# A change to a kernel

A Trainium2 kernel in raw Bass. Each change is traced through the code before it is run; then its result is given, and at the end why.

## The inputs

From the reference program:

~~~python
D_MODEL = 2048
BATCH = 1
SEQ = 256
DEPTH = 1
HEAD_DIM = 128
LRU_BLOCKS = 6
LRU_BD = 128
LRU_W = LRU_BLOCKS * LRU_BD
LRU_C = 8.0
CONV_W = 4
SWA_HEADS = 6
SWA_W = SWA_HEADS * HEAD_DIM
DILATED_PATTERNS = ((128, 1), (512, 4), (2048, 16))
SB_HEADS = 4
SB_W = SB_HEADS * HEAD_DIM
MIX_W = LRU_W + SWA_W + SB_W
IN_W = 2 * LRU_W + 3 * SWA_W + 3 * SB_W
Q_BLOCK = 128
REL_BUCKETS = 32
REL_MAX_DIST = 2048
PEER_HEADS = 8
PEER_NKEYS = 128
PEER_EXPERTS = PEER_NKEYS * PEER_NKEYS
PEER_DQ = 256
PEER_TOPK = 16
TOK_BLOCK = 128
NEG_INF = -1e30
EPS = 1e-6
kernel_name = "hybrid_lru_dilated_stickbreak_peer_block"
_drawn_inputs = setup_inputs
def setup_inputs(seed: int = 0) -> dict:
    key = jax.random.key(seed)
    ks = jax.random.split(key, 24)
    D = D_MODEL
    f32 = jnp.float32
    def nrm(k, shape, s):
        return jax.random.normal(k, shape, f32) * s
    u = jax.random.uniform(ks[13], (DEPTH, LRU_W), f32, minval=0.9, maxval=0.999)
    sig = u ** (1.0 / LRU_C)
    lam = jnp.log(sig) - jnp.log1p(-sig)
    return {
        "x": nrm(ks[0], (BATCH, SEQ, D), 1.0),
        "c": nrm(ks[1], (BATCH, D), 1.0),
        "w_mod": nrm(ks[2], (DEPTH, D, 6 * D), 0.5 * D ** -0.5),
        "b_mod": nrm(ks[3], (DEPTH, 6 * D), 0.02),
        "norm_mix": 1.0 + nrm(ks[4], (DEPTH, D), 0.02),
        "norm_ffn": 1.0 + nrm(ks[5], (DEPTH, D), 0.02),
        "w_in": nrm(ks[6], (DEPTH, D, IN_W), D ** -0.5),
        "conv_w": nrm(ks[7], (DEPTH, CONV_W, LRU_W), CONV_W ** -0.5),
        "conv_b": nrm(ks[8], (DEPTH, LRU_W), 0.02),
        "lru_w_rec": nrm(ks[9], (DEPTH, LRU_BLOCKS, LRU_BD, LRU_BD), LRU_BD ** -0.5),
        "lru_b_rec": nrm(ks[10], (DEPTH, LRU_W), 0.02),
        "lru_w_in": nrm(ks[11], (DEPTH, LRU_BLOCKS, LRU_BD, LRU_BD), LRU_BD ** -0.5),
        "lru_b_in": nrm(ks[12], (DEPTH, LRU_W), 0.02),
        "lru_lambda": lam,
        "rel_bias": nrm(ks[14], (REL_BUCKETS, SWA_HEADS), 0.1),
        "gnorm_lru": 1.0 + nrm(ks[15], (DEPTH, LRU_W), 0.02),
        "gnorm_swa": 1.0 + nrm(ks[16], (DEPTH, SWA_W), 0.02),
        "gnorm_sb": 1.0 + nrm(ks[17], (DEPTH, SB_W), 0.02),
        "w_out": nrm(ks[18], (DEPTH, MIX_W, D), MIX_W ** -0.5),
        "peer_wq": nrm(ks[19], (DEPTH, D, PEER_HEADS * PEER_DQ), D ** -0.5),
        "peer_subkeys": nrm(ks[20], (DEPTH, PEER_HEADS, 2, PEER_NKEYS, PEER_DQ // 2), (PEER_DQ // 2) ** -0.5),
        "peer_u": nrm(ks[21], (DEPTH, PEER_EXPERTS, D), D ** -0.5),
        "peer_v": nrm(ks[22], (DEPTH, PEER_EXPERTS, D), 1.0),
        "final_norm": 1.0 + nrm(ks[23], (D,), 0.02),
    }
def setup_inputs(seed=0):
    import zlib
    import numpy as np
    out = dict(_drawn_inputs(seed))
    spreads = {}
    factors = {'norm_mix': 3.73,
     'conv_b': 2.819,
     'lru_b_rec': 31.574,
     'lru_b_in': 24.613,
     'rel_bias': 3.337,
     'gnorm_lru': 96.27,
     'gnorm_swa': 99.625,
     'gnorm_sb': 124.255,
     'final_norm': 23.201,
     'norm_ffn': 18.718}
    for name, (base, spread) in spreads.items():
        noise = np.random.default_rng([zlib.crc32(name.encode()), seed]).standard_normal(out[name].shape)
        drawn = base * np.exp(spread * noise) if base else spread * noise
        out[name] = jnp.asarray(drawn.astype(out[name].dtype))
    for name, factor in factors.items():
        out[name] = (out[name] * factor).astype(out[name].dtype)
    return out
~~~

## The kernel

This version passes the check below. Parts that the changes do not touch are left out, as marked.

~~~python
from contextlib import ExitStack
import concourse.bass as bass
import numpy as np
from concourse import mybir
P = 128
F32 = mybir.dt.float32
F32R = mybir.dt.float32r
I32 = mybir.dt.int32
U32 = mybir.dt.uint32
ALU = mybir.AluOpType
ACT = mybir.ActivationFunctionType
AX = mybir.AxisListType
T = 256
TT = T // P
D = 2048
KD = D // P
EPS = 1e-6
LRU_N, SWA_H, SB_H = 6, 6, 4
CONV_W = 4
LRU_C = 8.0
HEAD_SCALE = 128.0 ** -0.5
PATTERNS = ((128, 1), (512, 4), (2048, 16))
BUCKETS, MAX_DIST = 32, 2048
NEG_INF = -1e30
TAKEN = -3.0e38
PEER_H, TOPK = 8, 16
HC = 2 * PEER_H
NB = 128
XA, QC, KC, VC, QB, KB, VB, GA, NZ = 0, 6, 10, 14, 18, 24, 30, 36, 42
N_OUT = NZ
N_WQ = N_OUT + KD
N_U = N_WQ + KD
W_RING = 4
N_SLAB = KD
# ... lines 35 to 38 left out
M_ALL = M_G2 + KD
M_RING0 = 6
M_RING = 4
M_MID = 24
GB = 2
FIRST = 12
EARLY = 20
LAG = 24
NV = NB // GB
assert LAG % (4 * GB) == 0
TAILS = LAG // GB // 4
V_TAIL = NV - 4 * TAILS + 2
GT = 4
TQ = 4
TW = T // TQ
SPREADS = T // GT
HOT_RING = 4
PAR = {}
# ... lines 57 to 62 left out
N_PAR = _at
CST = {"ident": (0, P), "iota": (P, P)}
N_CST = 2 * P
MIX = {"after": (0, P), "strict": (P, T), "bar": (P + T, T), "times": (P + 2 * T, T)}
N_MIX = P + 3 * T
N_SHIFT = T + P
class Steps:
    def __init__(self, engine, sem):
        self.engine, self.sem, self.n = engine, sem, 0
    def did(self, ins):
        ins.then_inc(self.sem, 1)
        self.n += 1
        return self.n
    def settle(self, n=None):
        self.engine.wait_ge(self.sem, self.n if n is None else n)
def hybrid_block(nc, xT, par, cst, mixc, shifts, relb, wmod, wst, lruw, subk, vtab, rel_dram, gates_dram, res_dram, out):
    ctx = ExitStack()
    with ctx:
        def sem(name):
            return ctx.enter_context(nc.semaphore(name))
        base = (nc.sbuf_base + 31) // 32 * 32
        size = (nc.sbuf_usable_end - base) // 4 - 8
        ctx.enter_context(nc.sbuf_tensor("slab", [P, size], F32))
        def at(name, kb, shape, dt=F32):
            assert kb * 256 + int(np.prod(shape)) <= size, name
            return nc.alloc_sbuf_tensor_at(name, [P, *shape], dt, offset=base + int(kb * 1024))
        par_sb = at("par_sb", 0, [N_PAR])
        cst_sb = at("cst_sb", 1, [N_CST])
        ones = at("ones", 2, [P])
        small = at("small", 2.5, [256])
        modv = at("modv", 3.5, [6, KD])
        coef = at("coef", 4, [2, KD])
        ms = at("ms", 4.25, [3, T])
        rstd = at("rstd", 7.25, [3, T])
# ... lines 97 to 157 left out
        yacc = at("yacc", 173.5, [D])
        gring = at("gring", 181.5, [2, TQ, GB, TW])
        praw = at("praw", 185.5, [2, GB, T])
        plo = at("plo", 185.5, [2, GB, T], F32R)
        phi = at("phi", 189.5, [2, GB, T], F32R)
        act_u = at("act_u", 193.5, [LAG, T])
        y0 = at("y0", 141.5, [D])
        res2 = at("res2", 109.5, [KD, T])
        squares3 = at("squares3", 61.5, [KD, T])
        ps = ctx.enter_context(nc.psum_tensor("ps", [P, 8, 512], F32))
        def banks(b, *shape):
            n = int(np.prod(shape))
            flat = ps[:, b:b + (n + 511) // 512, :].rearrange("p a b -> p (a b)")[:, 0:n]
            names = "abcd"[:len(shape)]
            if len(shape) == 1:
                return flat
            return flat.rearrange(f"p ({' '.join(names)}) -> p {' '.join(names)}",
                                  **{names[i]: shape[i] for i in range(1, len(shape))})
# ... lines 176 to 184 left out
        ps_so = banks(2, SWA_H, T)
        ps_ssq = [banks(5, 2, T)[:, 0], banks(5, 2, T)[:, 1], banks(6, T)]
        ps_sc = [banks(2 + i, TT, P) for i in range(4)]
        ps_spread = [banks(4 + i, GT, P) for i in range(HOT_RING)]
        ps_y0 = [banks(2 + i, 512) for i in range(4)]
        ps_y1 = [banks(6, 512), banks(7, 512)]
        def pcol(name, i=0, n=None):
            a, w = PAR[name]
            return par_sb[:, a + i:a + i + (w - i if n is None else n)]
        def mixcol(name, i=0):
            a, w = MIX[name]
            return mix_sb[:, a + i:a + w]
        ident, iota = cst_sb[:, 0:P], cst_sb[:, P:2 * P]
# ... lines 198 to 204 left out
        def mod_tile(m):
            if m < M_G1:
                slot = m % M_RING0
                return (mod_first[:, slot] if slot < 4 else mod_ring[slot - 4][:]), s_m0[slot], (m // M_RING0 + 1) * 16
            if m < M_G2:
                slot, turn = m % M_RING, (m - M_G1) // M_RING
            else:
                slot, turn = 2 + m % 2, (M_G2 - M_G1) // M_RING + (m - M_G2) // 2
            return mod_ring[slot][:], s_m[slot], (turn + 1) * 16
        def tile_of(tensor, i):
            return tensor[:, bass.ds(i, 1)].rearrange("p o t -> p (o t)")
# ... lines 216 to 226 left out
        s_sq, s_ssq, s_ms, s_root = sem("squared"), sem("square_sums"), sem("mean_squares"), sem("roots")
# ... lines 228 to 233 left out
        s_wmm, s_wev = sem("chunk_products"), sem("chunks_evacuated")
# ... lines 235 to 244 left out
        s_sqk = sem("x1_tiles_squared")
# ... lines 246 to 248 left out
        s_hot, s_gmm, s_gev = sem("one_hots"), sem("gates_spread"), sem("gates_staged")
        s_gst = [sem(f"gates_stored{q}") for q in range(TQ)]
        s_hhi, s_h1, s_h2 = sem("h_hi_tiles"), sem("h1_tiles"), sem("h2_tiles")
        s_whi, s_wlo, s_vhi, s_vlo = sem("w_hi_ready"), sem("w_lo_ready"), sem("v_hi_ready"), sem("v_lo_ready")
        s_pm, s_phi, s_plo = sem("weights_ready"), sem("weights_hi_ready"), sem("weights_lo_ready")
        s_y0mm, s_vmm, s_yadd = sem("y0_group_products"), sem("y1_products"), sem("y1_added")
        s_y0e, s_yt, s_x2, s_o, s_st = (sem("y0_evacuated"), sem("y_transposed"), sem("x2_tiles"), sem("out_tiles"),
                                        sem("out_stored"))
        block = ctx.enter_context(nc.Block())
        def stretch(engine, n0, n1, body, per=4):
            if n1 - n0 >= 2 * per:
                assert (n1 - n0) % per == 0
                with engine.Fori(0, (n1 - n0) // per) as i:
                    for j in range(per):
                        body((n0 + j) % per, i * per + (n0 + j), i, n0 + j)
            else:
                for n in range(n0, n1):
                    body(n % per, n, 0, n)
        def turns(i, n, ring, per=4):
            return i * (per // ring) + (n // ring + 1)
        @block.sync
        def _(sp):
# ... lines 271 to 276 left out
            def load_mod(m):
                tile, loaded, _ = mod_tile(m)
                sp.dma_start(tile, wmod[m]).then_inc(loaded, 16)
            def load_w(slot, n):
                sp.dma_start(wraw[:, slot], wst[bass.ds(n, 1)].rearrange("o p k c -> (o p) k c")).then_inc(s_w[slot], 16)
# ... lines 282 to 303 left out
            for m in range(M_G1 + M_MID + 2, M_G2):
                sp.wait_ge(s_modacc, m - M_RING + 1)
                load_mod(m)
            sp.wait_ge(s_wev, N_WQ)
            sp.dma_start(res_dram, res[:]).then_inc(s_spill, 16)
            for m in range(M_G2, M_ALL):
                sp.wait_ge(s_modacc, m - 1)
                load_mod(m)
            def load_v(j, n):
                sp.dma_start(vraw[:, j], vtab[bass.ds(n, 1)].rearrange("o p d -> (o p) d")).then_inc(s_v[j], 16)
            def load_g(half, n):
                sp.dma_start(gring[:, half].rearrange("p q b t -> p q (b t)"),
                             gates_dram[:, :, bass.ds(n * GB, GB), :].rearrange("q a b t -> a q (b t)")).then_inc(s_g[half], 16)
            lead = LAG + W_RING
            for g in range(2):
# ... lines 319 to 325 left out
                for j in range(GB):
                    load_v(g * GB + j, g * GB + j)
            def next_group(half, n):
                sp.wait_ge(s_pm, n - 1)
                load_g(half, n)
                sp.wait_ge(s_vmm, n * 4 - 4)
                for j in range(GB):
                    load_v(half * GB + j, n * GB + j)
# ... lines 334 to 340 left out
            def load_tail(slot, n):
                sp.dma_start(wraw[:, slot].rearrange("p k c -> p (k c)"),
                             vtab[bass.ds(n, 1)].rearrange("o p d -> (o p) d")).then_inc(s_w[slot], 16)
# ... lines 344 to 349 left out
            with sp.Fori(0, TAILS - 1) as i:
                for g in range(2):
                    n = V_TAIL - 2 + g
                    sp.wait_ge(s_pm, i * 4 + (n + 1))
                    load_g(g, i * 4 + (n + 2))
                    sp.wait_ge(s_vmm, i * 16 + (n + 1) * 4)
                    for j in range(GB):
                        load_v(g * GB + j, i * (4 * GB) + ((n + 4) * GB + j))
                for g in range(2):
                    n = V_TAIL + g
                    sp.wait_ge(s_pm, i * 4 + (n + 1))
                    load_g(g, i * 4 + (n + 2))
                    sp.wait_ge(s_vmm, i * 16 + (n + 1) * 4)
                    for j in range(GB):
                        load_tail((N_U + NB + g * GB + j) % W_RING, i * (4 * GB) + ((n + 4) * GB + j))
            for g in range(2):
                sp.wait_ge(s_pm, NV - 3 + g)
                load_g(g, NV - 2 + g)
        @block.tensor
        def _(pe):
            mm = nc.tensor.matmul
            flip = nc.tensor.transpose
            def three(dst, hi, lo, src_hi, src_lo, first, last):
                mm(dst, hi, src_hi, start=first, stop=False)
                mm(dst, hi, src_lo, start=False, stop=False)
                return mm(dst, lo, src_hi, start=False, stop=last)
            def chunk(j, n, i, k, src=hid, between=None, tiles=None, free=None):
                pe.wait_ge(s_wev, n - 1 if free is None else free)
                pe.wait_ge(s_w[j], turns(i, k, W_RING) * 16)
                for kk in range(KD):
                    if tiles:
                        pe.wait_ge(tiles[0], kk + 1)
                    r = mm(ps_w[k % 2], wraw[:, j, kk, :], src[:, kk, :], start=(kk == 0), stop=(kk == KD - 1))
                    if kk == KD - 1:
                        r.then_inc(s_wmm, 1)
                    if between:
                        between(kk)
            def sum_squares(dst, sq, tiles):
                for i, kk in enumerate(tiles):
                    r = mm(dst, ones[:], sq[:, kk, :], start=(i == 0), stop=(i == len(tiles) - 1))
                r.then_inc(s_ssq, 1)
            pe.wait_ge(s_ones, 1)
            pe.wait_ge(s_diag, 1)
# ... lines 393 to 395 left out
            for kk in range(KD):
                if kk % 4 == 0:
                    pe.wait_ge(s_sq, kk // 4 + 1)
                r = mm(banks(7, T), ones[:], squares0[:, kk, :], start=(kk == 0), stop=(kk == KD - 1))
            r.then_inc(s_ssq, 1)
            pe.wait_ge(s_relw, 1)
            pe.wait_ge(s_csrow, 1)
# ... lines 403 to 405 left out
            pe.wait_ge(s_relrow, 1)
            pe.wait_ge(s_ms, 1)
            for kk in range(N_SLAB):
                pe.wait_ge(s_w[kk % W_RING], (kk // W_RING + 1) * 16)
# ... lines 410 to 418 left out
            def turn_values(first, rounds):
                for g, (z0, h0) in enumerate(rounds):
                    for i in range(4):
                        tt, h = first[g][i]
                        r = flip(ps_vt[g][:, i, :], z[:, z0 + h, tt * P:(tt + 1) * P], ident)
                    r.then_inc(s_vt, 1)
# ... lines 425 to 494 left out
            def x1_square(tile, n, first=False, last=False):
                pe.wait_ge(s_sqk, n)
                r = mm(ps_ssq[2], ones[:], sq_ring[:, tile % 4, :], start=first, stop=last, skip_group_check=True)
                return r
            def out_chunk(j, n, i, k):
                chunk(j, n, i, k, tiles=(s_y,) if k == N_OUT else None)
                if k > N_OUT:
                    r = x1_square((k - N_OUT - 1) % 4, n - N_OUT, first=(k == N_OUT + 1 and isinstance(n, int)))
                    r.then_inc(s_ssq, 1)
# ... lines 504 to 510 left out
            def scores(hc):
                pe.wait_ge(s_wev, N_WQ + hc + 1)
                if hc >= 4:
                    pe.wait_ge(s_scr, hc - 3)
                for tt in range(TT):
                    r = mm(ps_sc[hc % 4][:, tt, :], qry[:, hc % 4, tt * P:(tt + 1) * P], subk_sb[:, hc, :],
                           start=True, stop=True)
                r.then_inc(s_sc, 1)
# ... lines 519 to 522 left out
            def h2_chunk(j, n, i, k):
                chunk(j, n, i, k, src=h32)
# ... lines 525 to 534 left out
            pe.wait_ge(s_pkr, 2)
            def spread(r_, n, first=False):
                pe.wait_ge(s_hot, n + 1)
                if not first:
                    pe.wait_ge(s_gev, n - (HOT_RING - 1))
                for t in range(GT):
                    r = mm(ps_spread[r_][:, t, :], hot_a[:, r_, t, :], hot_b[:, r_, t, :], start=True, stop=True)
                r.then_inc(s_gmm, 1)
            per = SPREADS // (EARLY - FIRST)
            def chunk_and_spreads(j, n, i, k):
                def between(kk):
                    if (kk + 1) % (KD // per) == 0:
                        m = (k - N_U - FIRST) * per + kk // (KD // per)
                        spread(m % HOT_RING, i * (4 * per) + m, first=(m < HOT_RING and isinstance(n, int)))
                chunk(j, n, i, k, src=h32, between=between)
# ... lines 550 to 552 left out
            def u_block(j, n, i, k):
                if k == N_U + EARLY:
                    pe.wait_ge(s_h, KD)
                pe.wait_ge(s_wlo, n - (N_U + EARLY - 1))
                pe.wait_ge(s_wev, n - 1)
                for kk in range(KD):
                    r = three(ps_w[k % 2], whi[:, j, kk, :], wlo[:, j, kk, :], h_hi[:, kk, :], h_lo[:, kk, :],
                              kk == 0, kk == KD - 1)
                r.then_inc(s_wmm, 1)
            for n in range(N_U + EARLY, N_U + LAG):
                u_block(n % 4, n, 0, n)
            v_ring = [(vhi[b], vlo[:, b]) for b in range(2 * GB)]
            w_ring = [tuple(w[:, (N_U + NB + b) % W_RING].rearrange("p k c -> p (k c)") for w in (whi, wlo))
                      for b in range(W_RING)]
            def v_group(half_, n, split, blocks, first=False, last=False):
                pe.wait_ge(s_plo, n + 1)
                for j in range(GB):
                    pe.wait_ge(split[0], split[1] + (j + 1))
                    wh, wl = phi[:, half_, j, 0:P], plo[:, half_, j, 0:P]
                    for u in range(4):
                        vh, vl = (v[:, u * 512:(u + 1) * 512] for v in blocks[j])
                        mm(ps_y0[u], wh, vh, start=(first and j == 0), stop=False, skip_group_check=True)
                        mm(ps_y0[u], wh, vl, start=False, stop=False, skip_group_check=True)
                        r = mm(ps_y0[u], wl, vh, start=False, stop=(last and j == GB - 1), skip_group_check=True)
                if last:
                    r.then_inc(s_y0mm, 1)
                for u in range(4):
                    if not (first and u < 2):
                        pe.wait_ge(s_yadd, n * 4 + (u - 1))
                    for j in range(GB):
                        wh, wl = phi[:, half_, j, P:T], plo[:, half_, j, P:T]
                        vh, vl = (v[:, u * 512:(u + 1) * 512] for v in blocks[j])
                        mm(ps_y1[u % 2], wh, vh, start=(j == 0), stop=False)
                        mm(ps_y1[u % 2], wh, vl, start=False, stop=False)
                        r = mm(ps_y1[u % 2], wl, vh, start=False, stop=(j == GB - 1))
                    r.then_inc(s_vmm, 1)
            def from_v(g, n, m, **kw):
                v_group(g, n, (s_vlo, m * GB), v_ring[g * GB:g * GB + GB], **kw)
            def from_w(g, n, m, **kw):
                v_group(g, n, (s_wlo, m - (N_U + EARLY)), w_ring[g * GB:g * GB + GB], **kw)
            loops = (NB - LAG) // (2 * GB)
            for g in range(2):
# ... lines 595 to 598 left out
            with pe.Fori(1, loops) as i:
                for g in range(2):
                    for j in range(GB):
                        n = N_U + LAG + g * GB + j
                        u_block(n % 4, i * (2 * GB) + n, i, n)
                    from_v(g, i * 2 + g, i * 2 + g)
            def turn(i, last=False):
                for g in range(2):
                    from_v(g, i * 4 + (V_TAIL - 2 + g), i * 2 + (V_TAIL - 2 + g))
                for g in range(2):
                    from_w(g, i * 4 + (V_TAIL + g), i * (2 * GB) + (N_U + NB + g * GB), last=(last and g == 1))
            with pe.Fori(0, TAILS - 1) as i:
                turn(i)
            turn(TAILS - 1, last=True)
            pe.wait_ge(s_y0e, 4)
            pe.wait_ge(s_yadd, NV * 4)
            for kk in range(KD):
                if kk >= 4:
                    pe.wait_ge(s_x2, kk - 3)
                flip(banks(kk % 4, TT, P)[:, 0, :], y0[:, kk * P:(kk + 1) * P], ident)
                flip(banks(kk % 4, TT, P)[:, 1, :], yacc[:, kk * P:(kk + 1) * P], ident).then_inc(s_yt, 1)
            for kk in range(KD):
                pe.wait_ge(s_sqk, KD + kk + 1)
                r = mm(banks(7, T), ones[:], squares3[:, kk, :], start=(kk == 0), stop=(kk == KD - 1))
                r.then_inc(s_ssq, 1)
        @block.scalar
        def _(act):
            A = nc.scalar.activation
            own = Steps(act, s_act)
            act.wait_ge(s_par, 16)
            A(csil, pcol("c"), ACT.Exp, scale=-1.0).then_inc(s_silu_e, 1)
            own.did(A(tiny[0], pcol("lam"), ACT.Abs))
            own.settle()
            A(tiny[1], tiny[0], ACT.Exp, scale=-1.0).then_inc(s_lam, 1)
            for q in range(4):
                act.wait_ge(s_x[q], 16)
                A(squares0[:, 4 * q:4 * q + 4], x0[:, 4 * q:4 * q + 4], ACT.Square).then_inc(s_sq, 1)
            act.wait_ge(s_csps, 1)
            A(csil_row[:], ps_csil.rearrange("p k c -> p (k c)"), ACT.Copy).then_inc(s_csrow, 1)
            def root(n, m):
                act.wait_ge(s_ms, n)
                A(ms[:, 0:m, :], ms[:, 0:m, :], ACT.Sqrt).then_inc(s_root, 1)
            root(1, 1)
            act.wait_ge(s_relps, 1)
            A(rel_rows[:], ps[:, 0:SWA_H, 0:N_SHIFT], ACT.Copy).then_inc(s_relrow, 1)
            def load_w(slot, n):
                act.dma_start(wraw[:, slot], wst[bass.ds(n, 1)].rearrange("o p k c -> (o p) k c")).then_inc(s_w[slot], 16)
            def multiplied(j, n, i, k):
                act.wait_ge(s_wmm, n + 1)
                load_w(j, n + 4)
            for kk in range(KD):
# ... lines 650 to 653 left out
                A(hid[:, kk, :], hid[:, kk, :], ACT.Identity, bias=modv[:, 0, kk:kk + 1],
                  scale=coef[:, 0, kk:kk + 1]).then_inc(s_h1, 1)
            for n in (N_SLAB - 3, N_SLAB - 2):
                multiplied(n % 4, n, 0, n)
            for n in range(N_SLAB):
                if n < N_SLAB - 2:
                    act.wait_ge(s_acc, n // 2 + 1)
                elif n == N_SLAB - 2:
                    multiplied((N_SLAB - 1) % 4, N_SLAB - 1, 0, N_SLAB - 1)
                A(z[:, n], ps_acc[n], ACT.Copy).then_inc(s_wev, 1)
            def evac(j, n, i, k):
                multiplied(j, n, i, k)
                A(tile_of(z, n if k < GA else n - GA), ps_w[k % 2], ACT.Copy).then_inc(s_wev, 1)
            stretch(act, 16, 18, evac)
            def values(first, m):
                for g in range(m):
                    act.wait_ge(s_vt, first + g + 1)
                    if first == 0:
                        A(vs[:, g, SWA_H:], ps_vt[g], ACT.Copy).then_inc(s_vev, 1)
                    elif g == 0:
                        A(vs[:, 0, 0:4], ps_vt[0], ACT.Copy).then_inc(s_vev, 1)
                    elif g == 1:
                        own.did(A(vs[:, 0, 4:6], ps_vt[1][:, 0:2], ACT.Copy))
                        A(vs[:, 1, 0:2], ps_vt[1][:, 2:4], ACT.Copy).then_inc(s_vev, 1)
                    else:
                        A(vs[:, 1, 2:6], ps_vt[2], ACT.Copy).then_inc(s_vev, 1)
# ... lines 680 to 737 left out
            def square_tile(j, n, i, k):
                multiplied(j, n, i, k)
                act.wait_ge(s_wev, n + 1)
                if not (isinstance(n, int) and n < N_OUT + 4):
                    act.wait_ge(s_ssq, n - (N_OUT + 4) + 1 + 4)
                A(sq_ring[:, (k - N_OUT) % 4, :], tile_of(res, n - N_OUT), ACT.Square).then_inc(s_sqk, 1)
# ... lines 744 to 753 left out
            def score_out(hc):
                act.wait_ge(s_sc, hc + 1)
                A(score[:, :, hc, :], ps_sc[hc % 4], ACT.Copy).then_inc(s_scr, 1)
# ... lines 757 to 763 left out
            def gelu(n, k, b):
                act.wait_ge(s_wmm, n + 1)
                A(tile_of(act_u, b % LAG), ps_w[k % 2], ACT.Gelu_apprx_tanh).then_inc(s_wev, 1)
            def early_gelu(b):
                n = N_U + b
                multiplied(n % 4, n, 0, n)
                gelu(n, n, b)
# ... lines 771 to 782 left out
            def w_hi(j, n, i, k):
                act.wait_ge(s_w[j], turns(i, k, W_RING) * 16)
                A(whi[:, j], wraw[:, j], ACT.Copy).then_inc(s_whi, 1)
# ... lines 786 to 802 left out
            def v_hi(b, i, m):
                act.wait_ge(s_v[b], i * 16 + (m + 1) * 16)
                A(vhi[b], vraw[:, b], ACT.Copy).then_inc(s_vhi, 1)
            def p_hi(half_, n):
                act.wait_ge(s_pm, n + 1)
                A(phi[:, half_], praw[:, half_], ACT.Copy).then_inc(s_phi, 1)
# ... lines 809 to 817 left out
            p_hi(0, 0)
            def ahead(g, i, u_next=True):
                n = i * 2 + g
                if u_next:
                    for j in range(GB):
                        k = N_U + LAG + GB + g * GB + j
                        w_hi(k % 4, 0, i, k)
                k = LAG + g * GB
                gelu(i * (2 * GB) + (N_U + k), k, i * (2 * GB) + k)
                for j in range(GB):
                    k = (g + 1) * GB + j
                    v_hi(k % 4, i, k // 4)
                p_hi(1 - g, n + 1)
                k = LAG + g * GB + 1
                gelu(i * (2 * GB) + (N_U + k), k, i * (2 * GB) + k)
# ... lines 833 to 838 left out
            def v_next(g, i, n, m):
                for j in range(GB):
                    v_hi(g * GB + j, i, m)
                p_hi(g, n)
            def w_next(g, i):
                for j in range(GB):
                    k = N_U + NB + g * GB + j
                    w_hi(k % 4, 0, i, k)
                p_hi(g, i * 4 + (V_TAIL + g))
# ... lines 848 to 853 left out
            v_next(1, 0, NV - 3, turn + TAILS - 1)
            w_next(0, TAILS - 1)
            w_next(1, TAILS - 1)
            act.wait_ge(s_y0mm, 1)
            for u in range(4):
                A(y0[:, u * 512:(u + 1) * 512], ps_y0[u], ACT.Copy).then_inc(s_y0e, 1)
            act.wait_ge(s_vmm, NV * 4)
            for kk in range(KD):
                act.wait_ge(s_x2, kk + 1)
                A(squares3[:, kk, :], res2[:, kk, :], ACT.Square).then_inc(s_sqk, 1)
            root(4, 1)
        @block.vector
        def _(dve):
            V = nc.vector
            own = Steps(dve, s_dve)
            def mean_root(srcs, sums, n, each=None):
                dve.wait_ge(s_ssq, sums)
                for i, (src, width) in enumerate(srcs):
                    r = V.tensor_scalar(ms[:, i, :], src, 1.0 / width, EPS, ALU.mult, ALU.add)
                    if i < len(srcs) - 1:
                        own.did(r)
                own.settle()
                r.then_inc(s_ms, 1)
                dve.wait_ge(s_root, n)
                for i in range(len(srcs)):
                    own.did(V.reciprocal(rstd[:, i, :], ms[:, i, :]))
                    if each:
                        own.settle()
                        each(i)
                own.settle()
            V.memset(ones[:], 1.0).then_inc(s_ones, 1)
            dve.wait_ge(s_silu_e, 1)
            own.did(V.tensor_scalar(csil, csil, 1.0, None, ALU.add)); own.settle()
# ... lines 887 to 889 left out
            V.tensor_tensor(diag[:], ident.unsqueeze(1).to_broadcast([P, KD, P]),
                            csil.unsqueeze(2).to_broadcast([P, KD, P]), ALU.mult).then_inc(s_diag, 1)
            own.did(V.tensor_scalar(scale1, pcol("b_mod", KD, KD), 1.0, None, ALU.add))
            def add_mods(m0, m1):
                for m in range(m0, m1):
                    tile, loaded, count = mod_tile(m)
                    dve.wait_ge(loaded, count)
                    V.scalar_tensor_tensor(tile, tile, 1.0, csil_row[:], ALU.mult, ALU.mult,
                                           accum_out=mod_sum[:, m:m + 1]).then_inc(s_modacc, 1)
            def part_done(part, m0):
                dve.wait_ge(s_modacc, m0 + KD)
                V.tensor_tensor(modv[:, part, :], mod_sum[:, m0:m0 + KD], pcol("b_mod", part * KD, KD),
                                ALU.add).then_inc(s_modv, 1)
            dve.wait_ge(s_lam, 1)
            e, s_, s2, acc = tiny[1], tiny[2], tiny[3], tiny[4]
# ... lines 905 to 931 left out
            def h_lower(hi, shift, base):
                for kk in range(KD):
                    dve.wait_ge(s_hhi, base + kk + 1)
                    V.scalar_tensor_tensor(h_lo[:, kk, :], hid[:, kk, :], modv[:, shift, kk:kk + 1],
                                           hi[:, kk, :].bitcast(F32), ALU.add, ALU.subtract).then_inc(s_h, 1)
# ... lines 937 to 959 left out
            def strict(w):
                return mixcol("strict")[:, 0:w].unsqueeze(1).to_broadcast([P, SB_H, w])
# ... lines 962 to 987 left out
            def swa_shift(i, l, src, width):
                dve.wait_ge(s_sl, i + 1)
                V.scalar_tensor_tensor(l[:], src, HEAD_SCALE, relbias[:, :, T - width:T], ALU.mult,
                                       ALU.add).then_inc(s_slr, 1)
                dve.wait_ge(s_slr, i + 1)
                top = stat[:, 8 * i:8 * i + SWA_H]
                own.did(V.tensor_reduce(top, l[:], AX.X, ALU.max)); own.settle()
                V.tensor_tensor(l[:], l[:], top.unsqueeze(2).to_broadcast([P, SWA_H, width]),
                                ALU.subtract).then_inc(s_sm, 1)
            def swa_probs(i, l, width):
                dve.wait_ge(s_se, i + 1)
                times = mixcol("times", T - width).unsqueeze(1).to_broadcast([P, SWA_H, width])
                own.did(V.tensor_tensor(l[:], l[:], times, ALU.mult)); own.settle()
                tot = stat[:, 16 + 8 * i:16 + 8 * i + SWA_H]
                own.did(V.tensor_reduce(tot, l[:], AX.X, ALU.add)); own.settle()
                own.did(V.reciprocal(tot, tot)); own.settle()
                V.tensor_tensor(l[:], l[:], tot.unsqueeze(2).to_broadcast([P, SWA_H, width]), ALU.mult).then_inc(s_sp, 1)
# ... lines 1005 to 1016 left out
            def y_tiles(mixer):
                for kk in range(*((0, 6), (6, 12), (12, 16))[mixer]):
                    src = hid[:, kk, :] if kk < 12 else yc[:, kk - 12, :]
                    V.scalar_tensor_tensor(hid[:, kk, :], src, pcol("gnorm", kk, 1), rstd[:, mixer, :], ALU.mult,
                                           ALU.mult).then_inc(s_y, 1)
            mean_root([(ps_ssq[0], 768), (ps_ssq[1], 768), (ps_ssq[2], 512)], 4, 2, y_tiles)
            def x1_tile(j, n, i, k):
                dve.wait_ge(s_wmm, n + 1)
                if k == N_OUT:
                    dve.wait_ge(s_res, 16)
                x_ = tile_of(res, n - N_OUT)
                V.scalar_tensor_tensor(x_, ps_w[k % 2], modv[:, 2, bass.ds(n - N_OUT, 1)], x_, ALU.mult,
                                       ALU.add).then_inc(s_wev, 1)
                m = M_G1 + M_MID + (k - N_OUT) * 3 // 2
                add_mods(m, M_G1 + M_MID + (k - N_OUT + 1) * 3 // 2)
# ... lines 1032 to 1066 left out
            for tt in range(TT):
# ... lines 1068 to 1093 left out
                own.did(V.reciprocal(tot, tot)); own.settle()
                V.tensor_tensor(gate, gate, tot.unsqueeze(2).to_broadcast(tri), ALU.mult).then_inc(s_pk, 1)
            dve.wait_ge(s_pkr, 2)
            def one_hots(r_, n, first=False):
                if not first:
                    dve.wait_ge(s_gmm, n - (HOT_RING - 1))
                V.tensor_tensor(hot_a[:, r_], iota.unsqueeze(1).to_broadcast([P, GT, P]),
                                picks[:, 0, bass.ds(n * GT, GT)].unsqueeze(2).to_broadcast([P, GT, P]), ALU.is_equal)
                for t in range(GT):
                    b, g = (picks[:, i, bass.ds(n * GT + t, 1)] for i in (1, 2))
                    r = V.tensor_scalar(hot_b[:, r_, t, :], iota, b, g, ALU.is_equal, ALU.mult)
                r.then_inc(s_hot, 1)
# ... lines 1106 to 1110 left out
            def w_lo(j, n):
                dve.wait_ge(s_whi, n - (N_U + EARLY - 1))
                V.tensor_tensor(wlo[:, j], wraw[:, j], whi[:, j].bitcast(F32), ALU.subtract).then_inc(s_wlo, 1)
            def v_lo(b, n):
                dve.wait_ge(s_vhi, n + 1)
                V.tensor_tensor(vlo[:, b], vraw[:, b], vhi[b].bitcast(F32), ALU.subtract).then_inc(s_vlo, 1)
            def p_mul(half_, n, first=False):
                dve.wait_ge(s_g[half_], (n - half_) * 8 + 16)
                for j in range(GB):
                    b = n * GB + j
                    r = V.tensor_tensor(praw[:, half_, j].rearrange("p (q t) -> p q t", q=TQ),
                                        tile_of(act_u, b % LAG).rearrange("p (q t) -> p q t", q=TQ),
                                        gring[:, half_, :, j, :], ALU.mult)
                r.then_inc(s_pm, 1)
            def p_lo(half_, n):
                dve.wait_ge(s_phi, n + 1)
                V.tensor_tensor(plo[:, half_], praw[:, half_], phi[:, half_].bitcast(F32),
                                ALU.subtract).then_inc(s_plo, 1)
# ... lines 1129 to 1131 left out
            for n in range(N_U + LAG, N_U + LAG + GB):
                w_lo(n % 4, n)
            dve.wait_ge(s_wev, N_U + GB)
            p_mul(0, 0)
            v_lo(0, 0)
            v_lo(1, 1)
            p_lo(0, 0)
            def add_y(n):
                for u in range(4):
                    dve.wait_ge(s_vmm, n * 4 + (u + 1))
                    y_ = yacc[:, u * 512:(u + 1) * 512]
                    if not isinstance(n, int) or n:
                        dve.wait_ge(s_yadd, n * 4 + (u - 3))
                    V.tensor_tensor(y_, y_, ps_y1[u % 2], ALU.add).then_inc(s_yadd, 1)
            def ahead(g, i, u_next=True, v_next=True):
                n = i * 2 + g
                if u_next:
                    for j in range(GB):
                        k = N_U + LAG + GB + g * GB + j
                        w_lo(k % 4, i * (2 * GB) + k)
                if v_next:
                    p_mul(1 - g, n + 1)
                    for j in range(GB):
                        k = (g + 1) * GB + j
                        v_lo(k % 4, i * (2 * GB) + k)
                    p_lo(1 - g, n + 1)
                add_y(n)
# ... lines 1159 to 1166 left out
            def v_next(g, n, m):
                p_mul(g, n)
                for j in range(GB):
                    v_lo(g * GB + j, m * GB + j)
                p_lo(g, n)
                add_y(n - 1)
            def w_next(g, n, m):
                p_mul(g, n)
                for j in range(GB):
                    w_lo((N_U + NB + g * GB + j) % 4, m + j)
                p_lo(g, n)
                add_y(n - 1)
            with dve.Fori(0, TAILS - 1) as i:
                v_next(1, i * 4 + (V_TAIL - 1), i * 2 + (V_TAIL - 1))
                for g in range(2):
                    w_next(g, i * 4 + (V_TAIL + g), i * 4 + (N_U + NB + g * GB))
                v_next(0, i * 4 + (V_TAIL + 2), i * 2 + V_TAIL)
            v_next(1, NV - 3, V_TAIL - 1 + 2 * (TAILS - 1))
            for g in range(2):
                w_next(g, NV - 2 + g, N_U + NB + 4 * (TAILS - 1) + g * GB)
            add_y(NV - 1)
            dve.wait_ge(s_back, 16)
            for kk in range(KD):
                dve.wait_ge(s_yt, kk + 1)
                V.scalar_tensor_tensor(res2[:, kk, :], banks(kk % 4, T), modv[:, 5, kk:kk + 1], res2[:, kk, :], ALU.mult,
                                       ALU.add).then_inc(s_x2, 1)
            mean_root([(banks(7, T), D)], 4 + 2 * KD, 4)
            for kk in range(KD):
                V.scalar_tensor_tensor(res2[:, kk, :], res2[:, kk, :], pcol("final_norm", kk, 1), rstd[:, 0, :],
                                       ALU.mult, ALU.mult).then_inc(s_o, 1)
        @block.gpsimd
        def _(pool):
            pool.wait_ge(s_relrow, 1)
            pool.dma_start(rel_dram.rearrange("h (p e) -> p h e", p=P), rel_rows[:]).then_inc(s_reld, 16)
            pool.wait_ge(s_reld, 16)
            pool.dma_start(relbias[:], rel_dram[:, P - 1:P - 1 + P * (N_SHIFT - 1)].rearrange(
                "h (p e) -> p h e", p=P)[:, :, 0:T]).then_inc(s_relt, 16)
            pool.wait_ge(s_spill, 16)
            pool.wait_ge(s_vmm, (NV - 2) * 4)
            pool.dma_start(res2[:], res_dram).then_inc(s_back, 16)
            for q in range(4):
                pool.wait_ge(s_o, 4 * q + 4)
                pool.dma_start(out[:, 4 * q:4 * q + 4], res2[:, 4 * q:4 * q + 4]).then_inc(s_st, 16)
            pool.wait_ge(s_st, 64)
def t5_bucket(dist):
    exact = BUCKETS // 2
    large = exact + (np.log(np.maximum(dist, 1) / exact) / np.log(MAX_DIST / exact) * (BUCKETS - exact)).astype(np.int32)
    return np.where(dist < exact, dist, np.minimum(large, BUCKETS - 1))
def constants():
    p = np.arange(P)[:, None]
    cst = np.zeros((P, N_CST + N_MIX), np.float32)
    def put(name, value):
        a, w = CST[name] if name in CST else (N_CST + MIX[name][0], MIX[name][1])
        cst[:, a:a + w] = value
# ... lines 1221 to 1231 left out
def kernel(x, c, w_mod, b_mod, norm_mix, norm_ffn, w_in, conv_w, conv_b, lru_w_rec, lru_b_rec, lru_w_in, lru_b_in,
# ... lines 1233 to 1236 left out
    A = np.asarray
    def cols(v):
        return A(v).reshape(-1, P).T
# ... lines 1240 to 1243 left out
    def chunks(w):
        return A(w).reshape(KD, P, -1, P).transpose(2, 1, 0, 3)
# ... lines 1246 to 1251 left out
    first = np.stack([wm[1], wm[0]], axis=1).reshape(2 * KD, P, D)
# ... lines 1253 to 1266 left out
    arrays = {k: np.ascontiguousarray(v) for k, v in arrays.items()}
    nc = bacc.Bacc("TRN2", target_bir_lowering=False, num_devices=1, dynamic_dma_scratch_size=4096)
    aps = {k: nc.dram_tensor(k, v.shape, mybir.dt.from_np(v.dtype), kind="ExternalInput").ap() for k, v in arrays.items()}
    gates = nc.dram_tensor("gates_dram", (TQ, P, NB, TW), F32, kind="Internal").ap()
    rel = nc.dram_tensor("rel_dram", (SWA_H, P * N_SHIFT), F32, kind="Internal").ap()
    kept = nc.dram_tensor("x1_dram", (P, KD, T), F32, kind="Internal").ap()
    out = nc.dram_tensor("out", (P, KD, T), F32, kind="ExternalOutput").ap()
    hybrid_block(nc, **aps, rel_dram=rel, gates_dram=gates, res_dram=kept, out=out)
    r = run_bass_kernel_spmd(nc, [arrays], core_ids=[0])
    y = r.results[0]["out"]
    return y.transpose(1, 0, 2).reshape(D, T).T.reshape(1, T, D)
~~~

## The check

Each version is built for the chip and then run in the instruction-level simulator with its race detector on. The run must end, and the outputs must be finite and agree with the reference within bounds. A version can fail by a data race, a semaphore race, a deadlock, NaN or inf, wrong values, a read of memory that it has not written, or a refusal by the build. The simulator fills memory that was never written with NaN and refuses most reads of bytes that still belong to an earlier tile.

## Change 1, to the kernel above

~~~diff
--- before.py
+++ after.py
@@ -164,6 +164,7 @@
         y0 = at("y0", 141.5, [D])
         res2 = at("res2", 109.5, [KD, T])
         squares3 = at("squares3", 61.5, [KD, T])
+        xs = at("xs", 45.5, [KD, T])
         ps = ctx.enter_context(nc.psum_tensor("ps", [P, 8, 512], F32))
         def banks(b, *shape):
             n = int(np.prod(shape))
@@ -188,6 +189,8 @@
         ps_spread = [banks(4 + i, GT, P) for i in range(HOT_RING)]
         ps_y0 = [banks(2 + i, 512) for i in range(4)]
         ps_y1 = [banks(6, 512), banks(7, 512)]
+        ps_end = ps_y1 + [banks(0, 512), banks(1, 512)]
+        ps_yt = banks(2, KD, P)
         def pcol(name, i=0, n=None):
             a, w = PAR[name]
             return par_sb[:, a + i:a + i + (w - i if n is None else n)]
@@ -252,8 +255,8 @@
         s_whi, s_wlo, s_vhi, s_vlo = sem("w_hi_ready"), sem("w_lo_ready"), sem("v_hi_ready"), sem("v_lo_ready")
         s_pm, s_phi, s_plo = sem("weights_ready"), sem("weights_hi_ready"), sem("weights_lo_ready")
         s_y0mm, s_vmm, s_yadd = sem("y0_group_products"), sem("y1_products"), sem("y1_added")
-        s_y0e, s_yt, s_x2, s_o, s_st = (sem("y0_evacuated"), sem("y_transposed"), sem("x2_tiles"), sem("out_tiles"),
-                                        sem("out_stored"))
+        s_y0e, s_yt, s_x2, s_xs, s_o, s_st = (sem("y0_evacuated"), sem("y_transposed"), sem("x2_quarters"), sem("x2_scaled"),
+                                              sem("out_quarters"), sem("out_stored"))
         block = ctx.enter_context(nc.Block())
         def stretch(engine, n0, n1, body, per=4):
             if n1 - n0 >= 2 * per:
@@ -365,6 +368,11 @@
             for g in range(2):
                 sp.wait_ge(s_pm, NV - 3 + g)
                 load_g(g, NV - 2 + g)
+            for half in range(TT):
+                for q in range(2):
+                    sp.wait_ge(s_o, 4 * half + 2 * q + 2)
+                    sp.dma_start(out[:, half, 8 * q:8 * q + 8], xs[:, 8 * q:8 * q + 8, half * P:(half + 1) * P]).then_inc(s_st, 16)
+            sp.wait_ge(s_st, 16 * 2 * TT)
         @block.tensor
         def _(pe):
             mm = nc.tensor.matmul
@@ -564,7 +572,7 @@
             v_ring = [(vhi[b], vlo[:, b]) for b in range(2 * GB)]
             w_ring = [tuple(w[:, (N_U + NB + b) % W_RING].rearrange("p k c -> p (k c)") for w in (whi, wlo))
                       for b in range(W_RING)]
-            def v_group(half_, n, split, blocks, first=False, last=False):
+            def first_half(half_, n, split, blocks, first=False, last=False):
                 pe.wait_ge(s_plo, n + 1)
                 for j in range(GB):
                     pe.wait_ge(split[0], split[1] + (j + 1))
@@ -576,16 +584,20 @@
                         r = mm(ps_y0[u], wl, vh, start=False, stop=(last and j == GB - 1), skip_group_check=True)
                 if last:
                     r.then_inc(s_y0mm, 1)
+            def second_half(half_, n, blocks, u, dst):
+                for j in range(GB):
+                    wh, wl = phi[:, half_, j, P:T], plo[:, half_, j, P:T]
+                    vh, vl = (v[:, u * 512:(u + 1) * 512] for v in blocks[j])
+                    mm(dst, wh, vh, start=(j == 0), stop=False)
+                    mm(dst, wh, vl, start=False, stop=False)
+                    r = mm(dst, wl, vh, start=False, stop=(j == GB - 1))
+                r.then_inc(s_vmm, 1)
+            def v_group(half_, n, split, blocks, first=False):
+                first_half(half_, n, split, blocks, first=first)
                 for u in range(4):
                     if not (first and u < 2):
                         pe.wait_ge(s_yadd, n * 4 + (u - 1))
-                    for j in range(GB):
-                        wh, wl = phi[:, half_, j, P:T], plo[:, half_, j, P:T]
-                        vh, vl = (v[:, u * 512:(u + 1) * 512] for v in blocks[j])
-                        mm(ps_y1[u % 2], wh, vh, start=(j == 0), stop=False)
-                        mm(ps_y1[u % 2], wh, vl, start=False, stop=False)
-                        r = mm(ps_y1[u % 2], wl, vh, start=False, stop=(j == GB - 1))
-                    r.then_inc(s_vmm, 1)
+                    second_half(half_, n, blocks, u, ps_y1[u % 2])
             def from_v(g, n, m, **kw):
                 v_group(g, n, (s_vlo, m * GB), v_ring[g * GB:g * GB + GB], **kw)
             def from_w(g, n, m, **kw):
@@ -602,24 +614,47 @@
                         n = N_U + LAG + g * GB + j
                         u_block(n % 4, i * (2 * GB) + n, i, n)
                     from_v(g, i * 2 + g, i * 2 + g)
-            def turn(i, last=False):
+            def turn_from_v(i):
                 for g in range(2):
                     from_v(g, i * 4 + (V_TAIL - 2 + g), i * 2 + (V_TAIL - 2 + g))
+            with pe.Fori(0, TAILS - 1) as i:
+                turn_from_v(i)
                 for g in range(2):
-                    from_w(g, i * 4 + (V_TAIL + g), i * (2 * GB) + (N_U + NB + g * GB), last=(last and g == 1))
-            with pe.Fori(0, TAILS - 1) as i:
-                turn(i)
-            turn(TAILS - 1, last=True)
+                    from_w(g, i * 4 + (V_TAIL + g), i * (2 * GB) + (N_U + NB + g * GB))
+            turn_from_v(TAILS - 1)
+            ends = [w_ring[g * GB:g * GB + GB] for g in range(2)]
+            for g in range(2):
+                m = (TAILS - 1) * (2 * GB) + (N_U + NB + g * GB)
+                first_half(g, NV - 2 + g, (s_wlo, m - (N_U + EARLY)), ends[g], last=(g == 1))
+            for u in range(4):
+                pe.wait_ge(s_yadd, (NV - 2) * 4 + (u - 1))
+                second_half(0, NV - 2, ends[0], u, ps_y1[u % 2])
             pe.wait_ge(s_y0e, 4)
-            pe.wait_ge(s_yadd, NV * 4)
             for kk in range(KD):
-                if kk >= 4:
-                    pe.wait_ge(s_x2, kk - 3)
-                flip(banks(kk % 4, TT, P)[:, 0, :], y0[:, kk * P:(kk + 1) * P], ident)
-                flip(banks(kk % 4, TT, P)[:, 1, :], yacc[:, kk * P:(kk + 1) * P], ident).then_inc(s_yt, 1)
-            for kk in range(KD):
-                pe.wait_ge(s_sqk, KD + kk + 1)
-                r = mm(banks(7, T), ones[:], squares3[:, kk, :], start=(kk == 0), stop=(kk == KD - 1))
+                r = flip(ps_yt[:, kk, :], y0[:, kk * P:(kk + 1) * P], ident)
+                if kk % 4 == 3:
+                    r.then_inc(s_yt, 1)
+            def turn_second(u):
+                pe.wait_ge(s_yadd, (NV - 1) * 4 + (u + 1))
+                pe.wait_ge(s_x2, u + 1)
+                for kk in range(4 * u, 4 * u + 4):
+                    r = flip(ps_yt[:, kk, :], yacc[:, kk * P:(kk + 1) * P], ident)
+                r.then_inc(s_yt, 1)
+            pe.wait_ge(s_wev, N_U + NB)
+            for u in range(4):
+                if u < 2:
+                    pe.wait_ge(s_yadd, (NV - 1) * 4 + (u - 1))
+                if u == 3:
+                    turn_second(0)
+                second_half(1, NV - 1, ends[1], u, ps_end[u])
+            for u in range(1, 4):
+                turn_second(u)
+            for half in range(TT):
+                for kk in range(KD):
+                    if kk % 4 == 0:
+                        pe.wait_ge(s_sqk, KD + 4 * half + kk // 4 + 1)
+                    r = mm(ps_y1[half][:, 0:P], ones[:], squares3[:, kk, half * P:(half + 1) * P], start=(kk == 0),
+                           stop=(kk == KD - 1))
                 r.then_inc(s_ssq, 1)
         @block.scalar
         def _(act):
@@ -857,11 +892,29 @@
             act.wait_ge(s_y0mm, 1)
             for u in range(4):
                 A(y0[:, u * 512:(u + 1) * 512], ps_y0[u], ACT.Copy).then_inc(s_y0e, 1)
-            act.wait_ge(s_vmm, NV * 4)
-            for kk in range(KD):
-                act.wait_ge(s_x2, kk + 1)
-                A(squares3[:, kk, :], res2[:, kk, :], ACT.Square).then_inc(s_sqk, 1)
-            root(4, 1)
+            def x2_square(half, u):
+                act.wait_ge(s_x2, 4 * half + u + 1)
+                A(squares3[:, 4 * u:4 * u + 4, half * P:(half + 1) * P], res2[:, 4 * u:4 * u + 4, half * P:(half + 1) * P],
+                  ACT.Square).then_inc(s_sqk, 1)
+            def x2_scale(half, u):
+                for kk in range(4 * u, 4 * u + 4):
+                    r = A(xs[:, kk, half * P:(half + 1) * P], res2[:, kk, half * P:(half + 1) * P], ACT.Copy,
+                          scale=pcol("final_norm", kk, 1))
+                r.then_inc(s_xs, 1)
+            for u in range(4):
+                x2_square(0, u)
+            x2_scale(0, 0)
+            x2_scale(0, 1)
+            for u in range(4):
+                x2_square(1, u)
+                if u < 2:
+                    x2_scale(0, 2 + u)
+            for half in range(TT):
+                act.wait_ge(s_ms, 4 + half)
+                A(ms[:, half, 0:P], ms[:, half, 0:P], ACT.Sqrt).then_inc(s_root, 1)
+                if half == 0:
+                    for u in range(4):
+                        x2_scale(1, u)
         @block.vector
         def _(dve):
             V = nc.vector
@@ -1136,13 +1189,15 @@
             v_lo(0, 0)
             v_lo(1, 1)
             p_lo(0, 0)
+            def add_sum(n, u, src):
+                dve.wait_ge(s_vmm, n * 4 + (u + 1))
+                y_ = yacc[:, u * 512:(u + 1) * 512]
+                if not isinstance(n, int) or n:
+                    dve.wait_ge(s_yadd, n * 4 + (u - 3))
+                V.tensor_tensor(y_, y_, src, ALU.add).then_inc(s_yadd, 1)
             def add_y(n):
                 for u in range(4):
-                    dve.wait_ge(s_vmm, n * 4 + (u + 1))
-                    y_ = yacc[:, u * 512:(u + 1) * 512]
-                    if not isinstance(n, int) or n:
-                        dve.wait_ge(s_yadd, n * 4 + (u - 3))
-                    V.tensor_tensor(y_, y_, ps_y1[u % 2], ALU.add).then_inc(s_yadd, 1)
+                    add_sum(n, u, ps_y1[u % 2])
             def ahead(g, i, u_next=True, v_next=True):
                 n = i * 2 + g
                 if u_next:
@@ -1184,16 +1239,30 @@
             v_next(1, NV - 3, V_TAIL - 1 + 2 * (TAILS - 1))
             for g in range(2):
                 w_next(g, NV - 2 + g, N_U + NB + 4 * (TAILS - 1) + g * GB)
-            add_y(NV - 1)
+            def x2_quarter(half, u):
+                dve.wait_ge(s_yt, 4 * half + u + 1)
+                for kk in range(4 * u, 4 * u + 4):
+                    x_ = res2[:, kk, half * P:(half + 1) * P]
+                    r = V.scalar_tensor_tensor(x_, ps_yt[:, kk, :], modv[:, 5, kk:kk + 1], x_, ALU.mult, ALU.add)
+                r.then_inc(s_x2, 1)
             dve.wait_ge(s_back, 16)
-            for kk in range(KD):
-                dve.wait_ge(s_yt, kk + 1)
-                V.scalar_tensor_tensor(res2[:, kk, :], banks(kk % 4, T), modv[:, 5, kk:kk + 1], res2[:, kk, :], ALU.mult,
-                                       ALU.add).then_inc(s_x2, 1)
-            mean_root([(banks(7, T), D)], 4 + 2 * KD, 4)
-            for kk in range(KD):
-                V.scalar_tensor_tensor(res2[:, kk, :], res2[:, kk, :], pcol("final_norm", kk, 1), rstd[:, 0, :],
-                                       ALU.mult, ALU.mult).then_inc(s_o, 1)
+            x2_quarter(0, 0)
+            for u in range(3):
+                x2_quarter(0, u + 1)
+                add_sum(NV - 1, u, ps_end[u])
+            x2_quarter(1, 0)
+            add_sum(NV - 1, 3, ps_end[3])
+            for u in range(1, 4):
+                x2_quarter(1, u)
+            for half in range(TT):
+                dve.wait_ge(s_ssq, 4 + KD + half + 1)
+                V.tensor_scalar(ms[:, half, 0:P], ps_y1[half][:, 0:P], 1.0 / D, EPS, ALU.mult, ALU.add).then_inc(s_ms, 1)
+                dve.wait_ge(s_root, 4 + half)
+                own.did(V.reciprocal(rstd[:, half, 0:P], ms[:, half, 0:P])); own.settle()
+                for u in range(4):
+                    dve.wait_ge(s_xs, 4 * half + u + 1)
+                    x_ = xs[:, 4 * u:4 * u + 4, half * P:(half + 1) * P]
+                    V.tensor_tensor(x_, x_, rstd[:, half:half + 1, 0:P].to_broadcast([P, 4, P]), ALU.mult).then_inc(s_o, 1)
         @block.gpsimd
         def _(pool):
             pool.wait_ge(s_relrow, 1)
@@ -1204,10 +1273,6 @@
             pool.wait_ge(s_spill, 16)
             pool.wait_ge(s_vmm, (NV - 2) * 4)
             pool.dma_start(res2[:], res_dram).then_inc(s_back, 16)
-            for q in range(4):
-                pool.wait_ge(s_o, 4 * q + 4)
-                pool.dma_start(out[:, 4 * q:4 * q + 4], res2[:, 4 * q:4 * q + 4]).then_inc(s_st, 16)
-            pool.wait_ge(s_st, 64)
 def t5_bucket(dist):
     exact = BUCKETS // 2
     large = exact + (np.log(np.maximum(dist, 1) / exact) / np.log(MAX_DIST / exact) * (BUCKETS - exact)).astype(np.int32)
@@ -1270,8 +1335,8 @@
     gates = nc.dram_tensor("gates_dram", (TQ, P, NB, TW), F32, kind="Internal").ap()
     rel = nc.dram_tensor("rel_dram", (SWA_H, P * N_SHIFT), F32, kind="Internal").ap()
     kept = nc.dram_tensor("x1_dram", (P, KD, T), F32, kind="Internal").ap()
-    out = nc.dram_tensor("out", (P, KD, T), F32, kind="ExternalOutput").ap()
+    out = nc.dram_tensor("out", (P, TT, KD, P), F32, kind="ExternalOutput").ap()
     hybrid_block(nc, **aps, rel_dram=rel, gates_dram=gates, res_dram=kept, out=out)
     r = run_bass_kernel_spmd(nc, [arrays], core_ids=[0])
     y = r.results[0]["out"]
-    return y.transpose(1, 0, 2).reshape(D, T).T.reshape(1, T, D)
+    return y.transpose(2, 0, 1, 3).reshape(D, T).T.reshape(1, T, D)
~~~

### Trace

1. Hunks in order.
 - `xs` is added at 45.5 KiB: KD·T·4 = 16 KiB, so 45.5 to 61.5, next to `squares3` (61.5 to 77.5).
 - `ps_end` = banks 6, 7, 0, 1. `ps_yt` = `banks(2, KD, P)`: 2048 columns, banks 2 to 5.
 - Semaphore `s_xs` is new; `s_x2` and `s_o` now count quarters.
 - SP gains four output DMAs from `xs`; Pool loses its output DMAs.
 - PE: `v_group` is split into `first_half` and `second_half`; the last two groups are reordered, transposes go into `ps_yt`, and sums run per token half.
 - ACT: the wait `s_vmm >= NV * 4` goes; squares and scaling run per half and quarter.
 - DVE: `add_sum`, `x2_quarter` and a per-half norm.
 - `out` becomes (P, TT, KD, P) and the host transpose changes.

2. Constants. NV = 64, TAILS = 24/2/4 = 3, V_TAIL = 64 − 12 + 2 = 54, N_U = 74. `turn_from_v(2)` gives groups 8 + 52 + g = 60, 61. The ends are 62 and 63. The Fori with i = 0, 1 covers 52 to 59. No group is lost. The w slots are (202 + b) % 4: group 62 uses slots 2 and 3, group 63 uses 0 and 1.

3. Does hoisting `first_half(1, 63)` above `second_half(0, 62)` deadlock? It waits `s_plo` >= 64. DVE gives that in `w_next(1, 63)`: `p_mul`, two `w_lo`, `p_lo`, all before `add_y(62)`. Earlier on DVE, `w_next(0, 62)` ends with `add_y(61)`, needing `s_vmm` 248, which group 61 supplies. ACT does `w_next(0..1, TAILS-1)` before its `s_y0mm` wait. SP's last `load_tail` waits at i = 1 need at most (4 + 55 + 1)·4 = 240. No cycle. `praw[1]` (aliased by `plo[1]`) is rewritten for group 63 only after `add_y(61)`, the last reader of that half being group 61.

4. `second_half(0, 62, u)` waits `s_yadd` >= 247 + u. For u = 0, add number 247 is group 61's u = 2, the last read of bank 6. For u = 1, 248 frees bank 7. For u = 2 and 3, 249 and 250 are group 62's own adds. Closed. `s_vmm` still takes four increments per group, in order, from PE alone.

5. Banks 2 to 5. `s_y0mm` rises after group 63's first half, whose `stop` ends the accumulation. ACT copies four banks to `y0`; PE flips only after `s_y0e` >= 4. Each transpose quarter, kk = 4u to 4u+3, fills 512 columns, exactly bank 2 + u. DVE's `x2_quarter(0, u)` waits `s_yt` >= u + 1, so it reads bank 2 + u while PE is already in the next bank. The Trainium skill's page on PSUM makes two engines in one bank and quadrant an error; here they never share one.

6. Second use of those banks. `turn_second(u)` waits `s_x2` >= u + 1, which is DVE's read of bank 2 + u for half 0, and `s_yadd` >= 252 + u + 1, which is the final add to yacc quarter u. `x2_quarter(1, u)` waits `s_yt` >= 5 + u. `s_yt` runs 1 to 4 for y0, then 5 to 8. Closed.

7. Last group's banks. u = 0 waits `s_yadd` >= 251 (bank 6's last add), u = 1 waits 252 (bank 7). u = 2 and 3 go to banks 0 and 1, which `gelu` reads as `ps_w` if that is where it lies (definition left out). `pe.wait_ge(s_wev, N_U + NB)` = 202 covers every gelu: u_block n waits n − 1 under a two-deep ring, so gelu n makes the count n + 1, and n = 201 makes 202. No conflict seen.

8. Can PE and DVE lock at the end? DVE: x2(0,0); x2(0,1), add 0; x2(0,2), add 1; x2(0,3), add 2; x2(1,0); add 3; x2(1,1..3). PE: products 0, 1, 2; `turn_second(0)`, needing add 0 and x2 1; product 3; then turns 1 to 3. Add 2 needs product 2, ahead of the turn. x2(1,0) needs the turn, which needs only add 0. Add 3 needs product 3, which follows the turn. No cycle. `s_back` waits on `s_vmm` >= 248, which group 61 completes.

9. The removed ACT wait `s_vmm >= NV * 4`. `squares3` may now be written while PE still reads group 63's slots 0 and 1, `phi[1]` and `plo[1]`. `x2_square(0, 0)` needs only `s_x2` 1, and `xs` follows at `s_x2` 4. Group 62's second half has completed, because MATMULs complete in program order and the y0 flips follow it. So the question is whether 45.5 to 77.5 meets slots 0 or 1 of `whi` or `wlo`. Their addresses are left out. `phi` and `plo` are at 185.5 to 193.5, clear of it. If the range held the h operands, they would be dead: ACT's gelus follow every `s_wmm`. Likewise `y0` at 141.5 may now be written while slots 2 and 3 are still read. This stays open, unshown either way.

10. ACT and DVE hand-offs. `s_x2` reaches 8; `x2_square(half, u)` waits 4·half + u + 1. `s_sqk` stands at KD = 16 before and goes to 24; PE waits 16 + 4·half + kk//4 + 1, in ACT's order of increments. `x2_scale(0, 0)` follows the wait for 4, and `x2_scale(1, u)` follows the wait for 8, so `res2` is final. `s_xs` goes up as (0,0) to (0,3), then (1,0) to (1,3), matching DVE's waits. Half 1 writes of `res2` touch other columns than half 0 reads.

11. Sums. Banks 6 and 7 are free once `turn_second(3)` saw `s_yadd` 256. The kept `r.then_inc(s_ssq, 1)` now sits in the `for half` body, so one increment per half; the old total before the tail was 4 + KD = 20, and DVE waits 21 and 22. `s_ms` and `s_root` stood at 3; the waits use 4 and 5. The reciprocal is settled before the multiply.

12. Operands. `ACT.Copy` with `scale=pcol(...)` is a [P,1] pointer scale; the Trainium skill's ScalarE page allows per-partition scale pointers. `rstd[:, half:half+1, 0:P]` broadcasts [P,1,P] to [P,4,P]. Each STT has one PSUM tensor and one SBUF tensor. Legal.

13. Output. `s_o` reaches 8; SP waits 2, 4, 6, 8, and each DMA moves [P,8,P] that nothing rewrites. `s_st` totals 64 = 16·2·TT. Host: (P, TT, KD, P) through transpose(2,0,1,3) is (KD, P, TT, P), reshaped to (D, T). Correct. Scaling by `final_norm` before `rstd` gives the same product.

14. Weighing. Every printed count, bank and order closes. The riskiest new access is the early write to `squares3` and `xs` of step 9, whose neighbours are unseen; the risk there is a data race. The riskiest printed access, the second transposes into banks 2 to 5, is closed by `pe.wait_ge(s_x2, u + 1)`. The forecast is a pass.

Verdict before the run: it passes the check (chance of passing: 80 in 100).

### Result

The version passed the check. It also gave the right result on a Trainium2 chip.

## Why change 1 passed

A near version failed with a data race:

~~~text
PsumBankConflict: PSUM bank conflict (core 0): DVE READ(ps) and the earlier PE WRITE(ps) both use PSUM bank 6, partitions 0-31, and nothing orders them: the earlier instruction is PE instruction #10256 and engine DVE is only synchronized with PE instructions through #10246.
Prior Instruction I-4352 :  PE Matmult out=[dt.float32@ps_set+3072:[[4096, 128], [1, 128]]] in=[dt.float32@squares3_132_set+2304:[[4096, 128], [1, 128]], dt.float32@ones_51_set:[[128, 128], [1, 128]]] start_tensor_calc=False stop_tensor_calc=False tile_size=(128, 128) tile_position=(0, 0) 
[cut]
~~~

From that version to this one:

~~~diff
--- before.py
+++ after.py
@@ -1256,5 +1256,5 @@
                 x2_quarter(1, u)
             for half in range(TT):
-                dve.wait_ge(s_ssq, 4 + KD + half)
+                dve.wait_ge(s_ssq, 4 + KD + half + 1)
                 V.tensor_scalar(ms[:, half, 0:P], ps_y1[half][:, 0:P], 1.0 / D, EPS, ALU.mult, ALU.add).then_inc(s_ms, 1)
                 dve.wait_ge(s_root, 4 + half)
~~~

The version holds because each half's sum of squares is counted before DVE reads it. The left-out lines keep `s_ssq` from being counted line by line, but the old waits fix the total: `mean_root(..., 4, 2, y_tiles)`, then one increment per out tile, 16, give 20. In the new tail `r.then_inc(s_ssq, 1)` stands in the `for half` body, so the halves make 21 and 22, and `dve.wait_ge(s_ssq, 4 + KD + half + 1)` asks for exactly those.

The near version asked for 20 and 21. Half 0's wait was met before its sum began. The message shows it: PE #10256 writes `ps_set+3072`, which is 6·512, bank 6, from `squares3` +2304, which is 9·256: half 0, kk = 9, mid-accumulation. DVE was ordered only through #10246, likely the last of the turns before the sums, so its `V.tensor_scalar` read bank 6 while PE wrote it. Half 1 would likewise pass on half 0's increment (not run).

The deciding rule is in the message: two engines in one bank and partitions need an order. The PSUM page agrees and says the chip raises an error and colliding readers mostly get wrong data; the near version on a chip was not run.

The trace in hindsight. The forecast was right. Step 11 decided it: one increment per half, 20 before the tail, waits 21 and 22, which is exactly the line where the near version differs. It gave the count but did not name the bank conflict that a wait one lower would cause.



Step 9 left open whether the earlier writes to `squares3`, `xs` and `y0` overlap slots of `whi` or `wlo` that PE still reads; the addresses are left out. The pass with the race detector settles that for this version. Step 7 leaned on the left-out definition of `ps_w`, and the pass leaves no conflict there. Step 14 ranked step 9 and the bank 2 to 5 reuse above the `s_ssq` wait.

To carry over. When a tail is regrouped so that a semaphore rises once per group instead of once per tile, recount the total before the tail and check that the wait of a consumer that uses only the first group is one above it, because here, on `s_ssq`, a wait one lower lets VectorE read a PSUM bank during the accumulation.
